# A change to a kernel

A Trainium2 kernel in raw Bass. Each change is traced through the code before it is run; then its result is given, and at the end why.

## The inputs

From the reference program:

~~~python
D_MODEL = 1024
BATCH = 1
SEQ = 1024
DEPTH = 1
N_MIXERS = 4
EPS = 1e-6
LN_EPS = 1e-5
CHUNK = 128
D_FF = 4 * D_MODEL
GM_WIDTH = 2 * D_MODEL
GM_GROUPS = 8
GM_GDIM = GM_WIDTH // GM_GROUPS
S5_WIDTH = D_MODEL
S5_GROUP = 16
S5_GROUPS = S5_WIDTH // S5_GROUP
S5_STATE = 64
S5_DT_MIN = 1e-3
S5_DT_MAX = 1e-1
RET_HEADS = max(4, D_MODEL // 256)
RET_DK = D_MODEL // RET_HEADS
RET_DV = 2 * RET_DK
RET_QD = RET_HEADS * RET_DK
RET_VD = RET_HEADS * RET_DV
ROPE_BASE = 10000.0
SC_WIDTH = D_MODEL
CONV_WIDTH = 3
kernel_name = "interleaved_hybrid_gmlp_s5_retnet_shortconv"
~~~

The reference program's inputs, by name, type and shape:

~~~text
x: float32 [1, 1024, 1024]
norm1_g: float32 [1, 1024]
norm2_g: float32 [1, 1024]
mlp_w1: float32 [1, 1024, 4096]
mlp_w2: float32 [1, 4096, 1024]
final_g: float32 [1024]
a_w_in: float32 [1, 1024, 4096]
a_ln_g: float32 [1, 2048]
a_ws: float32 [1, 8, 128, 128]
a_bs: float32 [1, 8, 128]
a_w_out: float32 [1, 2048, 1024]
b_w_in: float32 [0, 1024, 1024]
b_log_dt: float32 [0, 64]
b_a_re: float32 [0, 64, 64]
b_a_im: float32 [0, 64, 64]
b_b_re: float32 [0, 64, 64, 16]
b_b_im: float32 [0, 64, 64, 16]
b_c_re: float32 [0, 64, 16, 64]
b_c_im: float32 [0, 64, 16, 64]
b_d: float32 [0, 1024]
b_w_glu: float32 [0, 1024, 2048]
c_w_in: float32 [0, 1024, 6144]
c_gn_g: float32 [0, 2048]
c_w_out: float32 [0, 2048, 1024]
d_w_in: float32 [0, 1024, 3072]
d_conv_w: float32 [0, 3, 1, 1024]
d_w_out: float32 [0, 1024, 1024]
~~~

## The kernel

This version passes the check below. Parts that the changes do not touch are left out, as marked.

~~~python
from contextlib import ExitStack
import concourse.bass as bass
from concourse import mybir
F32 = mybir.dt.float32
F32R = mybir.dt.float32r
ALU = mybir.AluOpType
ACT = mybir.ActivationFunctionType
P = 128
T = 1024
D = 1024
W = 2 * D
F = 4 * D
GROUPS = 8
NB = 512
MT = T // P
KT = D // P
JT = W // P
BANKS = 8
QT = NB // P
EPS = 1e-6
LN_EPS = 1e-5
SINGLES = 8
DOUBLES = 3
SUMMED = [2, 3, 4, 5, 6, 7]
# ... lines 25 to 31 stand in the diff
CHAIN_START_DOUBLE = {0, 1, 5}
def kind(n):
    return "v" if n < 2 else "u" if n < 4 else "hid"
def slot(n, pos):
    return 7 * n + pos + (7 if n >= 4 else 0)
def slot_double(d, pos):
    return 28 + pos if d == 0 else 63 + 7 * (d - 1) + pos
def unit(n, pos, k):
    return 4 * (7 * n + pos) + k + (56 if n >= 4 else 0)
def unit_double(d, pos, k):
# ... lines 42 to 59 left out
def stored(s, n):
    return 16 * (SUMMED.index(n) + (0 if s in ("s1", "s2") and n > 3 else 1))
# ... lines 62 to 67 left out
def trunk(nc, x, norm1_g, norm2_g, mlp_w1, mlp_w2, final_g, a_w_in, a_ln_g, a_ws, a_bs, a_w_out, out):
# ... lines 69 to 75 left out
    with ExitStack() as ctx:
        def at(name, shape, offset, dt=F32):
            return nc.alloc_sbuf_tensor_at(name, shape, dt, offset=offset)
        def sem(name):
            return ctx.enter_context(nc.semaphore(name))
# ... lines 81 to 90 left out
        high = {s: at(f"{s}_high", [P, QT, NB], region(s), F32R) for s in REGIONS}
# ... lines 92 to 95 left out
        raw_a12 = at("raw_a12", [P, QT, NB], region("s4"))
        raw_s2 = at("raw_s2", [P, QT, NB], region("s4") + HALF)
        raw_s4 = at("raw_s4", [P, QT, NB], region("s4") + HALF)
        raw_s1 = at("raw_s1", [P, QT, NB], region("s1") + HALF)
        raw_a22 = at("raw_a22", [P, QT, NB], region("a22") + HALF)
        raw_of = {"a12": raw_a12, "s2": raw_s2, "s1": raw_s1, "s3": raw_s3, "s4": raw_s4, "a22": raw_a22}
        quad_a11 = at("quad_a11", [P, 4 * QT, P], region("a11"))
        quad_a21 = at("quad_a21", [P, 4 * QT, P], region("a22") + HALF)
        quad_a12 = at("quad_a12", [P, 4 * QT, P], region("s2"))
        quad_a22 = at("quad_a22", [P, 4 * QT, P], region("s1"))
        junk = at("junk", [P, 4, NB], region("s1"))
        junk_low = at("junk_low", [P, 4, NB], region("a22"))
# ... lines 108 to 112 left out
        pair_b11 = view(region("s2"), 2 * QT)
        pair_b12 = view(region("s3"), 2 * QT)
        pair_b22 = view(region("s4"), 2 * QT)
        pair_t2 = view(region("s1"), 2 * QT)
        left3 = view(region("a22"), QT)
# ... lines 118 to 122 left out
        pair_at = [ring_at, ring_at + HALF, region("a12"), region("a12") + HALF, region("s4")]
# ... lines 124 to 186 left out
            kb, fb = int(b[1]) - 1, int(b[2]) - 1
            if n < 4:
                c = (W + D * n if n < 2 else D * (n - 2)) + NB * fb
                return w_in_v[:, 4 * kb:4 * kb + 4, c:c + NB]
            kb = 1 - kb
            c = D * (n - 4) + NB * fb
            return w1_fours[:, kb, :, c:c + NB]
        def weight_double(d, h, b):
            kb, fb = int(b[1]) - 1, int(b[2]) - 1
            source, first = (w_out_v, 8 * h) if d == 0 else (w2_v, 16 * (d - 1) + 8 * h)
# ... lines 197 to 203 stand in the diff
        rows_landed = {b: sem(f"rows_landed_{b}") for b in BLOCKS}
        spare_landed = sem("spare_landed")
        v12_landed = sem("v12_landed")
        g1_landed = sem("g1_landed")
        gains_landed = sem("gains_landed")
        ws_landed = sem("ws_landed")
        bias_landed = sem("bias_landed")
        final_landed = sem("final_landed")
        g2_landed = sem("g2_landed")
        quads_landed = {b: sem(f"quads_landed_{b}") for b in ("a11", "a21", "a12", "a22")}
        pool_quads_landed = {b: sem(f"pool_quads_landed_{b}") for b in ("a21", "a12", "a22")}
# ... lines 215 to 227 left out
        combo_high = sem("combo_high")
# ... lines 229 to 269 left out
        def set_of(s):
            return range(4 * (s % 2), 4 * (s % 2) + 4)
        def chain_set(n):
            return set_of(slot(n, 0))
        def other_set(n):
            return set_of(slot(n, 1))
        def left_buffer(d, half):
            turn = half + (14 if d == 2 else 0)
            return turn % 3
        def left_index(d, half):
            b = left_buffer(d, half)
            if b == 2:
                return (region("a22") - BASE) // 2048
            return (q_at - BASE) // 2048 + 4 * ((0 if d == 0 else 2) + b)
        def right_index(pos):
            place = {0: "s2", 1: "s2", 2: "s1", 3: "s4", 4: "s3", 5: "s2", 6: "s1"}[pos]
# ... lines 286 to 295 left out
        Y_FINAL = {"c12": 3, "c22": 4, "c11": 5, "c21": 6}
# ... lines 297 to 304 left out
            return row.rearrange("p (h i) -> p h i", h=2)
        def result(bank):
            return ps[:, bank, :].rearrange("p (i h) -> p h i", h=2)
        def filled(eng, what, bank):
            eng.wait_ge(full[bank], fill[what, bank] + 1)
        def emptied(eng, what, bank):
            eng.wait_ge(drained[bank], fill[what, bank] + 1)
        def y_final(eng, blk):
            for bank in set_of(slot_double(0, Y_FINAL[blk])):
                emptied(eng, ("double", 0, Y_FINAL[blk]), bank)
# ... lines 315 to 321 stand in the diff
            if n == 0:
                return {"s2": k + 1, "s1": 5, "s4": 6}[s]
            return {"s3": 6 + k + 1, "s2": 10 + k + 1, "s1": 14 + k + 1, "s4": 18 + k + 1}[s]
        def u_scaled_count(n, blk):
            return 3 * (n - 2) + BLOCKS.index(blk) + 1
        block = ctx.enter_context(nc.Block())
        @block.tensor
        def _(pe):
            def begin_fill(what, bank):
                fill[what, bank] = fills[bank]
# ... lines 332 to 345 left out
            def single_unit(n, pos, k):
                s = S_SINGLE[pos]
                if n in (0, 4):
                    if s in STEPPED[n]:
# ... lines 350 to 354 left out
                for m in range(4):
                    bank = set_of(slot(n, pos))[m]
# ... lines 357 to 361 left out
                    if kind(n) == "v":
                        products(bank, high[s][:, k, c], low[s][:, k, c], ring_high[e][:, :], ring_low[e][:, :],
                                 start, stop, m == 0)
                    else:
                        products(bank, ring_high[e][:, c], ring_low[e][:, c], high[s][:, k, :], low[s][:, k, :],
                                 start, stop, m == 0)
            def first_unit():
                banks = set_of(slot(0, 0))
                rows_high, rows_low = high["a11"][:, 0, :], low["a11"][:, 0, :]
                pe.wait_ge(first_rounded, 1)
                pe.wait_ge(high_done, unit(0, 0, 0) + 1)
                for m in range(4):
                    begin_fill(("product", 0, 0), banks[m])
                    c = slice(m * P, (m + 1) * P)
                    mm = nc.tensor.matmul(ps[:, banks[m], :], rows_high[:, c], walked(ring_high[0][:, :]), start=True,
# ... lines 377 to 382 stand in the diff
                    nc.tensor.matmul(ps[:, banks[m], :], rows_low[:, c], walked(ring_high[0][:, :]), start=False,
                                     stop=False, skip_group_check=True)
                pe.wait_ge(low_done, unit(0, 0, 0) + 1)
                for m in range(4):
                    c = slice(m * P, (m + 1) * P)
                    nc.tensor.matmul(ps[:, banks[m], :], rows_high[:, c], walked(ring_low[0][:, :]), start=False,
                                     stop=False, skip_group_check=True)
            def double_unit(d, pos, k):
                pe.wait_ge(low_done, unit_double(d, pos, k) + 1)
                e = (k + 2) % 4
                left, right = (0, 1) if left_first(d, pos, k) else (1, 0)
                for m in range(4):
                    bank = set_of(slot_double(d, pos))[m]
# ... lines 396 to 401 left out
            def last_units():
                for m in range(4):
                    bank = set_of(slot_double(2, 6))[m]
# ... lines 405 to 424 left out
            def warm(count):
                for _ in range(count):
                    nc.tensor.matmul(ps[:, 0, 0:P], ident[:, :], ident[:, :], start=True, stop=True)
            def turn_g1():
                pe.wait_ge(g1_landed, 16)
                begin_fill("g1", 7)
                nc.tensor.transpose(ps[:, 7, 0:KT], g1_rows[:, :], ident[0:KT, 0:KT]).then_inc(full[7], 1)
            def turn_gains():
                pe.wait_ge(gains_landed, 16)
                bank = other_set(1)[1]
# ... lines 435 to 441 stand in the diff
                                             ident[:, :])
                tr.then_inc(full[4 + k], 1)
            def turn(blk, banks):
                tb, kb = int(blk[1]) - 1, int(blk[2]) - 1
                pe.wait_ge(x_landed[blk], 16)
                for k in range(4):
                    begin_fill(("turn", 0, blk), banks[k])
                    f = (4 * kb + k) * P
                    for c in range(4):
                        tr = nc.tensor.transpose(ps[:, banks[k], c * P:(c + 1) * P],
# ... lines 452 to 461 left out
            def single(n):
                for pos in range(7):
                    for k in range(4):
# ... lines 465 to 468 left out
                        if n == 0 and pos == 0 and k == 0:
                            first_turn(2)
                            first_turn(3)
                        if n == 0 and pos == 0 and k > 0:
                            turn({1: "a12", 2: "a21", 3: "a22"}[k], set_of(1))
# ... lines 474 to 476 left out
                        if pos == 4 and k == 1 and kind(n) == "u":
                            if n == 2:
                                for bank in other_set(1)[2:4]:
                                    emptied(pe, "ws", bank)
# ... lines 481 to 486 left out
                    mini(n, "c12")
            def double(d):
                for pos in range(7):
                    for k in range(4 if (d, pos) == (2, 6) else 8):
                        double_unit(d, pos, k)
                        if d == 0 and pos == 0 and k == 3:
                            mini(3, "c21")
            pe.wait_ge(ident_done, 1)
            warm(4)
# ... lines 496 to 503 stand in the diff
            for n in range(4, 8):
                single(n)
            double(1)
            double(2)
            last_units()
        @block.sync
        def _(sp):
            counts = {}
            def load(key, dst, src, signal, name):
# ... lines 513 to 538 left out
            def left_freed(d, half):
# ... lines 540 to 545 left out
                elif half == 2:
                    n = 3 if d == 0 else 7
                    filled(sp, ("product", n, 6), set_of(slot(n, 6))[3])
# ... lines 549 to 553 left out
            def block_ready(n, blk):
                if kind(n) == "u":
                    sp.wait_ge(gated, block_piece(n - 2, blk, 3))
                elif kind(n) == "v" and blk == "c21":
                    for bank in chain_set(n):
                        emptied(sp, ("product", n, 6), bank)
                else:
                    sp.wait_ge(acted, acted_count(n, blk, 3))
            def store_block(n, blk):
# ... lines 563 to 565 left out
                else:
                    store_sum(n, {"c11": "a11", "c22": "a22", "c12": "a12"}[blk], block_of[blk])
            def store_s(n, i):
                s, src = [("s3", spare[:, :, :]), ("s1", block_of["c21"]), ("s2", block_of["c22"]),
# ... lines 570 to 585 left out
            def single(n):
# ... lines 587 to 599 left out
                if kind(n) == "u":
                    if prev in SUMMED:
                        sp.wait_ge(sum_stored["s1"], stored("s1", prev))
# ... lines 603 to 614 left out
                if n in (3, 7):
                    filled(sp, ("product", n, 2), set_of(slot(n, 2))[3])
# ... lines 617 to 641 left out
                else:
# ... lines 643 to 645 left out
                    filled(sp, ("product", n, 4), set_of(slot(n, 4))[3])
# ... lines 647 to 654 left out
                else:
                    filled(sp, ("product", n, 5), set_of(slot(n, 5))[3])
# ... lines 657 to 671 left out
            def double(d):
# ... lines 673 to 675 left out
                if d < 2:
# ... lines 677 to 683 left out
                    sp.wait_ge(sum_stored["a11"], last)
# ... lines 685 to 704 left out
                    for blk, s in (("c22", "s2"), ("c21", "s1"), ("c12", "s4")):
# ... lines 706 to 749 left out
                if d == 0:
                    load_quads("a11", "c12", quad_a11)
# ... lines 752 to 757 left out
                if d == 0:
                    y_final(sp, "c22")
                    move_quads(sp, "a21", "c22", quad_a21, (0, 1))
# ... lines 761 to 764 left out
                if d == 0:
# ... lines 766 to 768 left out
                    move_quads(sp, "a12", "c11", quad_a12, (0, 1))
                    sp.wait_ge(quads_landed["a12"], 128)
                    sp.wait_ge(pool_quads_landed["a12"], 128)
                    sp.dma_start(y_of("c11"), block_of["c11"]).then_inc(y_stored["c11"], 16)
                    sp.wait_ge(low_done, unit_double(0, 6, 3) + 1)
                    load_sum("t2", "b12")
                    sp.wait_ge(low_done, unit_double(0, 6, 7) + 1)
                    load_weight(4, "b22")
                    y_final(sp, "c21")
                    sp.wait_ge(low_done, unit_double(0, 6, 7) + 1)
                    move_quads(sp, "a22", "c21", quad_a22, (0, 1))
                    sp.wait_ge(quads_landed["a22"], 128)
                    sp.wait_ge(pool_quads_landed["a22"], 128)
                    sp.wait_ge(low_done, unit(4, 0, 3) + 1)
                    load_sum("t3", "b11")
# ... lines 784 to 795 stand in the diff
            load_weight(0, "b12")
            sp.wait_ge(*landed["b21", 0])
            load_weight(0, "b22")
            sp.dma_start(ws_nat[:, :, :], ws_v).then_inc(ws_landed, 16)
            sp.dma_start(bias[:, :, :].rearrange("p g t -> p (g t)"),
                         a_bs.rearrange("a g t -> a (g t)").to_broadcast([P, GROUPS * P])).then_inc(bias_landed, 16)
            sp.dma_start(gain_rows[:, :], a_ln_g.rearrange("a (k p) -> (a k) p", p=P)).then_inc(gains_landed, 16)
            sp.dma_start(g2_fours[:, :, :], norm2_g.rearrange("a (h p j) -> p (a h) j", h=2, j=4)).then_inc(g2_landed, 16)
            for n in range(4):
                single(n)
# ... lines 806 to 819 left out
        def _(act):
# ... lines 821 to 830 left out
            def split_high(n, pos, k):
                if pos == 7:
                    n, pos = n + 1, 0
                u = unit(n, pos, k)
                if u == 0:
                    act.wait_ge(first_landed, 16)
                elif u == 1:
                    act.wait_ge(second_landed, 16)
                else:
                    right_ready(n, pos)
                if n == 4 and pos == 0 and k < 2:
                    act.wait_ge(unit_begun, done(unit_double(0, 6, 6)))
                elif n == 4 and pos == 0:
                    filled(act, ("double", 0, 6), set_of(slot_double(0, 6))[3])
                elif u >= 4 and k < 3:
                    act.wait_ge(unit_begun, done(u - 4))
                elif u >= 4:
                    before = (n, pos - 1) if pos else (n - 1, 6)
                    filled(act, ("product", *before), set_of(slot(*before))[3])
                nc.scalar.activation(ring_high[k][:, :], right_place(n, pos)[:, k, :], ACT.Copy)\
                  .then_inc(high_done, 1)
            def split_pair_high(d, pos, k):
# ... lines 853 to 865 left out
                if d < 2 and j < 2:
                    filled(act, ("product", last, 1), set_of(slot(last, 1))[3])
                elif d < 2 and j == 2:
                    act.wait_ge(unit_begun, done(u - 5))
                elif d < 2 and j == 3:
                    filled(act, ("product", last, 6), set_of(slot(last, 6))[3])
# ... lines 872 to 875 left out
                else:
                    before = (d, pos - 1) if pos else (d - 1, 6)
                    filled(act, ("double", *before), set_of(slot_double(*before))[3])
                nc.scalar.activation(pair_high[pair_entry(d, pos, k)][:, :, :], pair_of(d, pos, k), ACT.Copy)\
# ... lines 880 to 885 left out
            def evict_turned(blk, banks, steps=range(4)):
                dst = {"a11": raw_a11, "a12": raw_a12, "a21": raw_a21, "a22": raw_a22}[blk]
                kb = int(blk[2]) - 1
                for k in steps:
                    f = 4 * kb + k
                    filled(act, ("turn", 0, blk), banks[k])
                    if blk == "a11":
                        act.wait_ge(combo_low, k + 1)
                    nc.scalar.activation(dst[:, k, :], ps[:, banks[k], :], ACT.Copy, scale=g1[:, f:f + 1])\
                      .then_inc(drained[banks[k]], 1)
            def first_high(k):
                filled(act, ("turn", 0, "a11"), 4 + k)
                nc.scalar.activation(high["a11"][:, k, :], ps[:, 4 + k, :], ACT.Copy, scale=g1[:, k:k + 1])\
                  .then_inc(combo_high, 1)
            def scale_a11(steps):
                act.wait_ge(g2_landed, 16)
                for k in steps:
                    act.wait_ge(y_turned, k + 1)
                    nc.scalar.activation(raw_a11[:, k, :], raw_a11[:, k, :], ACT.Copy,
                                         scale=g2_fours[:, 1, k:k + 1]).then_inc(y_scaled, 1)
            def high_a11():
                for k in range(4):
                    act.wait_ge(y_scaled, k + 1)
                    nc.scalar.activation(high["a11"][:, k, :], raw_a11[:, k, :], ACT.Copy).then_inc(combo_high, 1)
            def high_turned(s, steps=range(4)):
                if s == "a12":
                    act.wait_ge(unit_begun, done(unit_double(0, 6, 5)))
                for k in steps:
                    act.wait_ge(y_turned, {"a12": 8, "a22": 12}[s] + k + 1)
                    nc.scalar.activation(high[s][:, k, :], raw_of[s][:, k, :], ACT.Copy,
                                         scale=g2_fours[:, 0, k:k + 1]).then_inc(combo_high, 1)
            def high_step(n, s, k):
# ... lines 918 to 926 stand in the diff
            def snap(n, i):
                pos, blk = [(0, "c11"), (2, "c12"), (3, "c22")][i]
                banks = set_of(slot(n, pos))
                if n in (1, 2):
                    act.wait_ge(v_stored[blk], 16 * n)
                    act.wait_ge(ln_counted, block_piece(n - 1, blk, 3))
                elif n == 4:
                    act.wait_ge(y_stored[blk], 16)
                elif n > 2:
                    act.wait_ge(s_summed, s_sum(n - 1, 0))
                    act.wait_ge(sum_stored[["a11", "s4", "s2"][i]], stored(["a11", "s4", "s2"][i], n - 1))
                for m in range(4):
                    filled(act, ("product", n, pos), banks[m])
                    nc.scalar.activation(halves(block_of[blk][:, m, :]), result(banks[m]), ACT.Copy,
                                         scale=-1.0 if n >= 4 and blk == "c12" else 1.0)\
                      .then_inc(drained[banks[m]], 1)
            def finished(n, blk, m):
                pos = {"c11": 1, "c22": 4, "c12": 5, "c21": 6}[blk]
                bank = set_of(slot(n, pos))[m]
# ... lines 946 to 948 left out
                emptied(act, ("product", n, pos), bank)
                return halves(block_of[blk][:, m, :])
            def activate(n, blk):
                banks = chain_set(n)
                if blk == "c21":
# ... lines 954 to 958 left out
                    elif n > 4:
                        act.wait_ge(sum_stored["s1"], stored("s1", n - 1))
# ... lines 961 to 968 left out
                if kind(n) == "u":
                    for m in range(4):
                        if blk == "c21":
                            emptied(act, ("product", n, 6), banks[m])
# ... lines 973 to 981 left out
                for m in range(4):
                    if blk == "c21":
                        emptied(act, ("product", n, 6), banks[m])
# ... lines 985 to 996 left out
            def square_rows(d, blk, sums, signal, steps=range(4)):
                tb, fb = int(blk[1]) - 1, int(blk[2]) - 1
                pos = Y_FINAL[blk]
                if blk == "c12":
                    act.wait_ge(sum_stored["s3"], 32 if d == 0 else 16 * len(SUMMED))
                for m in steps:
                    emptied(act, ("double", d, pos), set_of(slot_double(d, pos))[m])
                    nc.scalar.activation(spare[:, m, :], block_of[blk][:, m, :], ACT.Square,
                                         accum_out=sums[:, fb, 4 * tb + m:4 * tb + m + 1]).then_inc(signal, 1)
# ... lines 1006 to 1018 stand in the diff
                    for k in range(4):
                        split_high(4, 1, k)
                    snap(4, 0)
                    high_step(4, "s2", 0)
                    split_high(4, 2, 0)
                    high_step(4, "s2", 1)
                    split_high(4, 2, 1)
                    split_high(4, 2, 2)
                    high_step(4, "s2", 2)
                    split_high(4, 2, 3)
                    high_step(4, "s2", 3)
                    split_high(4, 3, 0)
                    high_step(4, "s1", 0)
                    split_high(4, 3, 1)
                    high_step(4, "s1", 1)
                    split_high(4, 3, 2)
                    snap(4, 1)
                    high_step(4, "s1", 2)
                    high_step(4, "s1", 3)
                    split_high(4, 3, 3)
                    high_combo(4, "s3")
                    split_high(4, 4, 0)
                    split_high(4, 4, 1)
                    activate(4, "c11")
                else:
                    if kind(n - 1) == "u":
                        normalise(n - 1, "c21")
                        split_high(n, 1, 0)
                        activate(n - 1, "c21")
                    else:
                        activate(n - 1, "c21")
                        split_high(n, 1, 0)
                    for k in range(1, 4):
                        split_high(n, 1, k)
                if n == 0:
                    for k in range(4):
                        high_step(0, "s2", k)
                if n != 4:
                    split_high(n, 2, 0)
                    split_high(n, 2, 1)
                    if n == 0:
                        square_x((0, 1, 2, 3), NB, D)
                    else:
                        snap(n, 0)
                    split_high(n, 2, 2)
                    split_high(n, 2, 3)
                    if n == 2:
                        act.wait_ge(ln_step, MT + 1)
                        nc.scalar.activation(ln_std[:, :], ln_ve[:, :], ACT.Sqrt).then_inc(ln_rooted, 1)
                    split_high(n, 3, 0)
                if n == 0:
                    act.wait_ge(x_squared, 8)
                    high_step(0, "s1", 0)
                    high_step(0, "s1", 1)
                    split_high(0, 3, 1)
                    high_step(0, "s1", 2)
                    high_step(0, "s1", 3)
                    high_combo(0, "s3")
                    split_high(0, 3, 2)
                    square_x((4, 5), 0, D)
                    square_x((6, 7), 0, D)
# ... lines 1080 to 1105 left out
                if n in (0, 4):
                    high_combo(n, "s4")
# ... lines 1108 to 1115 left out
                if n == 0:
                    high_combo(0, "a22")
                if n == 4:
                    high_turned("a22")
# ... lines 1120 to 1133 left out
            def double(d):
                for pos in range(7):
# ... lines 1136 to 1163 left out
                    for k in range(4):
# ... lines 1165 to 1170 left out
                        elif d == 0:
                            split_high(3, 7, k)
                            if k > 0:
                                high_turned("a12", {1: (0, 1), 2: (2,), 3: (3,)}[k])
            act.wait_ge(ident_done, 1)
            nc.scalar.activation(table_load[:, :], ident[:, 0:1], ACT.Sqrt)
            def square_x(steps, first, end):
                for m in steps:
                    if (m, first) in ((0, NB), (4, 0)):
                        act.wait_ge(x_landed["a12" if m == 0 else "a21"], 16)
                    if m == 4:
                        act.wait_ge(x_landed["a22"], 16)
                    half = first // NB
                    if m < 4:
                        blocks = slice(m, m + 1)
                        if half:
                            act.wait_ge(x_squared, m + 1)
                    else:
                        blocks = slice(2 * (m % 2), 2 * (m % 2) + 2)
                        if m > 5:
                            act.wait_ge(x_squared, m + 3)
                    nc.scalar.activation((junk if m < 4 else junk_low)[:, blocks, :], rows[:, m, first:end].rearrange("p (b f) -> p b f", f=NB),
                                         ACT.Square, accum_out=x_sq[:, half, m:m + 1]).then_inc(x_squared, 1)
            act.wait_ge(eps_set, 1)
            split_high(0, 0, 0)
# ... lines 1196 to 1206 stand in the diff
            for n in range(4, 8):
                single(n)
            double(1)
            double(2)
            def finish_b(m):
                act.wait_ge(o_multiplied, m + 1)
                act.wait_ge(o_step, 3 if m < 4 else m)
                nc.scalar.activation(rows[:, m, NB:], rows[:, m, NB:], ACT.Copy, scale=o_rstd[:, m:m + 1])\
                  .then_inc(o_done_b, 1)
            for m in range(4):
# ... lines 1217 to 1226 left out
        def _(dve):
            def s3_rows(k):
                filled(dve, ("turn", 0, "a21"), 4 + k)
                emptied(dve, ("turn", 0, "a11"), 4 + k)
                dve.wait_ge(gains_negated, 1)
                nc.vector.scalar_tensor_tensor(out=raw_s3[:, k, :], in0=ps[:, 4 + k, :], scalar=neg_g1[:, k:k + 1],
                                               in1=raw_a11[:, k, :], op0=ALU.mult, op1=ALU.add)\
                  .then_inc(drained[4 + k], 1)
            def scale_u(n, blk):
                pos, half = {"c11": 1, "c22": 4, "c12": 5}[blk], int(blk[1]) - 1
                for bank in set_of(slot(n, pos)):
                    emptied(dve, ("product", n, pos), bank)
# ... lines 1239 to 1309 left out
            def first_low(k):
                if k == 0:
                    dve.wait_ge(first_rounded, 1)
                else:
                    dve.wait_ge(combo_high, k)
                nc.vector.scalar_tensor_tensor(out=low["a11"][:, k, :], in0=ps[:, 4 + k, :], scalar=g1[:, k:k + 1],
                                               in1=high["a11"][:, k, :].bitcast(F32), op0=ALU.mult, op1=ALU.subtract)\
                  .then_inc(combo_low, 1)
            def low_a11(n, k):
                dve.wait_ge(combo_high, high_count(n, "a11", k))
                nc.vector.tensor_tensor(low["a11"][:, k, :], raw_a11[:, k, :], high["a11"][:, k, :].bitcast(F32),
                                        ALU.subtract).then_inc(combo_low, 1)
            def low_turned(s, steps=range(4)):
                for k in steps:
                    dve.wait_ge(combo_high, high_count(4, s, k))
                    nc.vector.scalar_tensor_tensor(out=low[s][:, k, :], in0=raw_of[s][:, k, :],
                                                   scalar=g2_fours[:, 0, k:k + 1],
                                                   in1=high[s][:, k, :].bitcast(F32), op0=ALU.mult, op1=ALU.subtract)\
                      .then_inc(combo_low, 1)
            def low_step(n, s, k):
                dve.wait_ge(combo_high, high_count(n, s, k))
                nc.vector.tensor_tensor(low[s][:, k, :], raw_of[s][:, k, :], high[s][:, k, :].bitcast(F32),
                                        ALU.subtract).then_inc(combo_low, 1)
            def low_combo(n, s):
                dve.wait_ge(combo_high, high_count(n, s))
                nc.vector.tensor_tensor(low[s][:, :, :], raw_of[s][:, :, :], high[s][:, :, :].bitcast(F32),
                                        ALU.subtract).then_inc(combo_low, 1)
            def turn_y(blk, steps=range(4)):
                src, dst = {"a11": (quad_a11, raw_a11), "a21": (quad_a21, raw_a21), "a12": (quad_a12, raw_a12),
                            "a22": (quad_a22, raw_a22)}[blk]
                dve.wait_ge(quads_landed[blk], 64 if blk == "a11" else 128)
                if blk != "a11":
                    dve.wait_ge(pool_quads_landed[blk], 128)
                dve.wait_ge(low_done, unit_double(0, 3 if blk == "a12" else 4, 7) + 1)
                for j in steps:
                    nc.vector.transpose(dst[:, j, :], src[:, :, j:P:4]).then_inc(y_turned, 1)
            def s2_step(k):
                emptied(dve, ("turn", 0, "a22"), set_of(1)[k])
                emptied(dve, ("turn", 0, "a21"), set_of(1)[k])
                nc.vector.tensor_tensor(raw_s2[:, k, :], raw_a22[:, k, :], raw_s3[:, k, :], ALU.subtract)\
                  .then_inc(combo_sum, 1)
            def sum_combo(n, s):
                if s == "s1":
                    dve.wait_ge(combo_sum, combo_sum_count(n, "s2"))
                    args = raw_s1[:, :, :], raw_s2[:, :, :], raw_a11[:, :, :], ALU.add
                else:
                    dve.wait_ge(combo_sum, combo_sum_count(n, "s1"))
                    args = raw_s4[:, :, :], raw_a12[:, :, :], raw_s2[:, :, :], ALU.subtract
                nc.vector.tensor_tensor(*args).then_inc(combo_sum, 1)
            def sum_turned(s, steps=range(4)):
                for k in steps:
# ... lines 1361 to 1365 left out
                    elif s == "s2":
# ... lines 1367 to 1369 left out
                    else:
                        dve.wait_ge(combo_sum, combo_sum_count(4, "s1"))
                        out, left, gain, right, op = raw_s4, raw_a12, g2_fours[:, 0, :], raw_s2, ALU.add
                    nc.vector.scalar_tensor_tensor(out=out[:, k, :], in0=left[:, k, :], scalar=gain[:, k:k + 1],
                                                   in1=right[:, k, :], op0=ALU.mult, op1=op).then_inc(combo_sum, 1)
            def add_block(n, blk, steps=range(4)):
# ... lines 1376 to 1379 left out
                for m in steps:
                    bank = set_of(slot(n, pos))[m]
                    emptied(dve, ("product", n, kept), set_of(slot(n, kept))[m])
# ... lines 1383 to 1389 left out
            def add_rows(d, pos, steps=range(4)):
                blk = ADD_TO[pos]
                tb = int(blk[1]) - 1
                before = {3: (d, 2), 4: (d, 1), 5: (d, 0)}.get(pos)
                if before is None and d < 2:
                    dve.wait_ge(*landed["rows", d, blk])
                elif before is None:
                    before = d - 1, Y_FINAL[blk]
                for m in steps:
                    bank = set_of(slot_double(d, pos))[m]
                    filled(dve, ("double", d, pos), bank)
                    if before:
                        emptied(dve, ("double", *before), set_of(slot_double(*before))[m])
# ... lines 1403 to 1409 left out
            def count_v(n, blk):
                tb, fb = int(blk[1]) - 1, int(blk[2]) - 1
                for m in range(4):
                    if blk == "c21":
                        emptied(dve, ("product", n, 6), chain_set(n)[m])
# ... lines 1415 to 1432 left out
            def gate_product(n, blk, m):
# ... lines 1434 to 1439 left out
                emptied(dve, ("mini", n, blk), bank)
# ... lines 1441 to 1453 left out
            def sum_s(n, i):
# ... lines 1455 to 1474 left out
                elif i == 2:
                    dve.wait_ge(sum_stored["a22"], 16 * (last + 1))
                    dve.wait_ge(s_summed, s_sum(n, 0))
                    args = c["c22"], c["c22"], spare[:, :, :], ALU.subtract
                else:
                    dve.wait_ge(sum_stored["a12"], 16 * (last + 1))
                    dve.wait_ge(s_summed, s_sum(n, 2))
                    s2 = left3[:, :, :] if n == 3 else c["c22"]
                    args = c["c12"], c["c12"], s2, ALU.subtract
                nc.vector.tensor_tensor(*args).then_inc(s_summed, 1)
            def sum_s1(k):
                dve.wait_ge(combo_sum, combo_sum_count(4, "s2", k))
                nc.vector.tensor_tensor(raw_s1[:, k, :], raw_s2[:, k, :], raw_a11[:, k, :], ALU.add)\
                  .then_inc(combo_sum, 1)
            def turned_products():
                low_turned("a12", [0])
                split_low(4, 1, 0)
                low_turned("a12", [1])
                split_low(4, 1, 1)
                sum_turned("s3", [2, 3])
                low_turned("a12", [2])
                split_low(4, 1, 2)
                turn_y("a22", [0])
                sum_turned("s2", [0])
                low_turned("a12", [3])
                split_low(4, 1, 3)
                low_step(4, "s2", 0)
                turn_y("a22", [1])
                sum_turned("s2", [1])
                split_low(4, 2, 0)
                low_step(4, "s2", 1)
                turn_y("a22", [2])
                sum_turned("s2", [2])
                split_low(4, 2, 1)
                split_low(4, 2, 2)
                low_step(4, "s2", 2)
                turn_y("a22", [3])
                sum_turned("s2", [3])
                split_low(4, 2, 3)
                low_step(4, "s2", 3)
# ... lines 1515 to 1517 left out
                low_step(4, "s1", 0)
                add_block(4, "c11", [1, 2, 3])
                sum_s1(1)
                split_low(4, 3, 1)
                low_step(4, "s1", 1)
                sum_s1(2)
                sum_s1(3)
                low_step(4, "s1", 2)
                split_low(4, 3, 2)
                low_step(4, "s1", 3)
                split_low(4, 3, 3)
            def single(n):
# ... lines 1530 to 1543 stand in the diff
                    turned_products()
                else:
                    split_low(n, 1, 0)
                    sum_t(n, 0)
                    split_low(n, 1, 1)
                    if kind(prev) == "u":
                        gate(prev, "c21")
                    split_low(n, 1, 2)
                    split_low(n, 1, 3)
                if n != 4:
                    sum_t(n, 1)
                    if n == 0:
# ... lines 1556 to 1566 stand in the diff
                    if summed:
                        sum_s(prev, 1)
                    split_low(n, 2, 2)
                    if summed:
                        sum_s(prev, 2)
                    split_low(n, 2, 3)
                if n in (1, 2):
                    count_v(prev, "c21")
                if n == 2:
                    dve.wait_ge(ln_counted, 32)
# ... lines 1577 to 1586 left out
                if n != 4:
                    add_block(n, "c11")
                    split_low(n, 3, 0)
                    if n == 0:
                        low_step(0, "s1", 0)
                        low_step(0, "s1", 1)
# ... lines 1593 to 1595 left out
                if n == 0:
                    low_step(0, "s1", 2)
                    low_step(0, "s1", 3)
                    low_combo(0, "s3")
# ... lines 1600 to 1629 left out
                if n == 4:
                    low_combo(4, "s3")
# ... lines 1632 to 1644 left out
                if kind(n) == "u":
                    for kept in (2, 3):
                        for bank in set_of(slot(n, kept)):
                            emptied(dve, ("product", n, kept), bank)
# ... lines 1649 to 1651 left out
                if n in (0, 4):
                    low_combo(n, "s4")
# ... lines 1654 to 1669 left out
                else:
# ... lines 1671 to 1676 left out
                    if n == 0:
                        low_combo(0, "a22")
                    if n == 4:
                        low_turned("a22")
# ... lines 1681 to 1695 left out
            def double(d):
# ... lines 1697 to 1734 left out
                for pos in range(1, 7):
# ... lines 1736 to 1749 left out
                    if d == 0 and pos == 6:
                        turn_y("a21", [2])
                        low_a11(4, 2)
                        low_a11(4, 3)
                    for k in range(4, 8):
# ... lines 1755 to 1760 left out
                        if d == 0 and pos == 5 and k < 7:
                            turn_y("a11", [k - 3])
                        if d == 0 and pos == 5 and k == 7:
                            turn_y("a21", [0])
                        if d == 0 and pos == 6 and k == 4:
                            turn_y("a21", [3])
                        if d == 0 and pos == 6 and k == 5:
                            sum_turned("s3", [0, 1])
                        if d == 0 and pos == 6 and k > 5:
                            turn_y("a12", [k - 6])
# ... lines 1771 to 1778 left out
                    for k in range(4):
                        if d == 0 and pos in (4, 5) and k == 3:
                            add_rows(0, pos)
                        if pos == 6 and d == 0 and k == 2:
                            add_rows(0, 6)
                            turn_y("a12", [2])
                        if pos == 6 and d == 0 and k == 3:
                            turn_y("a12", [3])
                        if pos < 6 or d == 1:
# ... lines 1788 to 1792 left out
                            if (d, pos, k) == (0, 4, 2):
                                turn_y("a11", [0])
# ... lines 1795 to 1797 left out
                            if (d, pos, k) == (0, 5, 1):
                                turn_y("a21", [1])
# ... lines 1800 to 1811 left out
                nc.vector.scalar_tensor_tensor(out=rows[:, m, 0:NB], in0=rows[:, m, 0:NB], scalar=o_rstd[:, m:m + 1],
                                               in1=final_b[:, 0:NB], op0=ALU.mult, op1=ALU.mult).then_inc(o_done, 1)
            filled(dve, "g1", 7)
            nc.vector.tensor_scalar(neg_g1[:, :], ps[:, 7, 0:KT], -1.0, None, ALU.mult).then_inc(gains_negated, 1)
            nc.vector.tensor_copy(gains[:, 0:KT], ps[:, 7, 0:KT]).then_inc(drained[7], 1)
            emptied(dve, "g1", 7)
            filled(dve, ("turn", 0, "a11"), 4)
            nc.vector.tensor_scalar(high["a11"][:, 0, :], ps[:, 4, :], g1[:, 0:1], None, ALU.mult)\
              .then_inc(first_rounded, 1)
            first_low(0)
# ... lines 1822 to 1831 stand in the diff
            for n in range(4, 8):
                single(n)
            double(1)
            double(2)
            finish_a(1)
            finish_a(2)
            add_rows(2, 6, [0])
            finish_a(3)
            for i, m in enumerate((4, 5, 6, 7)):
                dve.wait_ge(o_rooted, m - 2)
# ... lines 1842 to 1849 left out
        def _(pool):
# ... lines 1851 to 1875 left out
            move_quads(nc.gpsimd, "a21", "c22", quad_a21, (2, 3), pool_quads_landed)
            pool.wait_ge(low_done, unit_double(0, 5, 7) + 1)
            y_final(pool, "c11")
            move_quads(nc.gpsimd, "a12", "c11", quad_a12, (2, 3), pool_quads_landed)
            pool.wait_ge(low_done, unit_double(0, 6, 7) + 1)
            y_final(pool, "c21")
            move_quads(nc.gpsimd, "a22", "c21", quad_a22, (2, 3), pool_quads_landed)
# ... lines 1883 to 1903 left out
~~~

## The check

Each version is built for the chip and then run in the instruction-level simulator with its race detector on. The run must end, and the outputs must be finite and agree with the reference within bounds. A version can fail by a data race, a semaphore race, a deadlock, NaN or inf, wrong values, a read of memory that it has not written, or a refusal by the build. The simulator fills memory that was never written with NaN and refuses most reads of bytes that still belong to an earlier tile.

## Change 1, to the kernel above

~~~diff
--- before.py
+++ after.py
@@ -25,7 +25,7 @@
 S_SINGLE = ["a11", "a12", "s2", "s1", "s3", "s4", "a22"]
 S_DOUBLE = ["a11", "s1", "s2", "s4", "s3", "a12", "a22"]
 COMBOS = ["a12", "s2", "s1", "s3", "s4", "a22"]
-STEPPED = {0: ["a11", "s2", "s1"], 4: ["a11", "a12", "s2", "s1", "a22"]}
+STEPPED = {0: ["a11", "a12", "s2", "s1"], 4: ["a11", "a12", "s2", "s1", "a22"]}
 REGIONS = ["a11", "a12", "a22", "s2", "s3", "s4", "s1"]
 BLOCKS = ["c11", "c22", "c12", "c21"]
 CHAIN_START = {0, 1, 3}
@@ -197,7 +197,7 @@
             return source[:, first + 4 * kb:first + 4 * kb + 4, NB * fb:NB * (fb + 1)]
         def summed_of(d, h):
             return (2, 4, 6)[d] + h
-        x_landed = {b: sem(f"x_landed_{b}") for b in ("a11_left", "a11_right", "a12", "a21", "a22")}
+        x_landed = {b: sem(f"x_landed_{b}") for b in ("a11_first", "a11_second", "a11_right", "a12", "a21", "a22")}
         quarter_landed = [sem(f"quarter_landed{i}") for i in range(4)]
         pair_landed = {(b, h): sem(f"pair_landed_{b}_{h}") for b in ("b11", "b12", "b22") for h in range(2)}
         left3_landed = sem("left3_landed")
@@ -315,7 +315,7 @@
         def combo_count(n, s, k=3):
             before = ["a11"] + COMBOS
             before = sum(4 if b in STEPPED[n] else 1 for b in before[:before.index(s)])
-            return (16 if n == 4 else 0) + before + (k if s in STEPPED[n] else 0) + 1
+            return (19 if n == 4 else 0) + before + (k if s in STEPPED[n] else 0) + 1
         def high_count(n, s, k=3):
             return combo_count(n, s, k) - 1
         def combo_sum_count(n, s, k=3):
@@ -377,6 +377,7 @@
                                           stop=False, skip_group_check=True)
                     if m == 0:
                         mm.then_inc(unit_begun, 1)
+                first_turn(1)
                 pe.wait_ge(combo_low, 1)
                 for m in range(4):
                     c = slice(m * P, (m + 1) * P)
@@ -435,7 +436,7 @@
                 begin_fill("gains", bank)
                 nc.tensor.transpose(ps[:, bank, 0:JT], gain_rows[:, :], ident[0:JT, 0:JT]).then_inc(full[bank], 1)
             def first_turn(k):
-                pe.wait_ge(x_landed["a11_left" if k < 2 else "a11_right"], 16)
+                pe.wait_ge(x_landed[["a11_first", "a11_second", "a11_right", "a11_right"][k]], 16)
                 begin_fill(("turn", 0, "a11"), 4 + k)
                 for c in range(4):
                     tr = nc.tensor.transpose(ps[:, 4 + k, c * P:(c + 1) * P], rows[:, c, k * P:(k + 1) * P],
@@ -496,8 +497,7 @@
             turn_g1()
             warm(2)
             first_turn(0)
-            first_turn(1)
-            warm(2)
+            warm(3)
             for n in range(4):
                 single(n)
             double(0)
@@ -784,12 +784,13 @@
                     sp.dma_start(y_of("c21"), block_of["c21"]).then_inc(y_stored["c21"], 16)
             def load_x(blk, t, f, width):
                 sp.dma_start(rows[:, t:t + 4, f:f + width], x_v[:, t:t + 4, f:f + width]).then_inc(x_landed[blk], 16)
-            load_x("a11_left", 0, 0, NB // 2)
+            load_x("a11_first", 0, 0, P)
             sp.dma_start(quarter[0][:, 0:1, :], weight(0, "b11")[:, 0:1, :]).then_inc(first_landed, 16)
-            load_x("a11_right", 0, NB // 2, NB // 2)
+            load_x("a11_second", 0, P, P)
             sp.dma_start(quarter[0][:, 1:2, :], weight(0, "b11")[:, 1:2, :]).then_inc(second_landed, 16)
+            load_x("a11_right", 0, 2 * P, 2 * P)
+            load_x("a12", 0, NB, NB)
             load(("b11", 0), quarter[0][:, 2:4, :], weight(0, "b11")[:, 2:4, :], quarter_landed[0], "quarter0")
-            load_x("a12", 0, NB, NB)
             load_x("a21", 4, 0, NB)
             load_weight(0, "b21")
             load_x("a22", 4, NB, NB)
@@ -918,9 +919,9 @@
                 act.wait_ge(combo_sum, combo_sum_count(n, s, k))
                 nc.scalar.activation(high[s][:, k, :], raw_of[s][:, k, :], ACT.Copy).then_inc(combo_high, 1)
             def high_combo(n, s):
-                if s in ("a12", "a22"):
+                if s == "a22":
                     for bank in set_of(1):
-                        emptied(act, ("turn", 0, s), bank)
+                        emptied(act, ("turn", 0, "a22"), bank)
                 else:
                     act.wait_ge(combo_sum, combo_sum_count(n, "s1" if (n, s) == (0, "s3") else s))
                 nc.scalar.activation(high[s][:, :, :], raw_of[s][:, :, :], ACT.Copy).then_inc(combo_high, 1)
@@ -1006,13 +1007,16 @@
             def single(n):
                 if n == 0:
                     evict_turned("a12", set_of(1))
-                    high_combo(0, "a12")
+                    for k in range(4):
+                        emptied(act, ("turn", 0, "a12"), set_of(1)[k])
+                        nc.scalar.activation(high["a12"][:, k, :], raw_a12[:, k, :], ACT.Copy).then_inc(combo_high, 1)
                     split_high(0, 1, 0)
                     split_high(0, 1, 1)
-                    square_x((0, 1, 2, 3), 0, NB)
                     split_high(0, 1, 2)
+                    square_x((0,), 0, NB)
                     split_high(0, 1, 3)
                     evict_turned("a22", set_of(1))
+                    square_x((1, 2, 3), 0, NB)
                     act.wait_ge(x_squared, 4)
                     snap(0, 0)
                 elif n == 4:
@@ -1196,11 +1200,11 @@
             emptied(act, "g1", 7)
             first_high(1)
             split_high(0, 0, 1)
-            split_high(0, 0, 2)
             first_high(2)
-            split_high(0, 0, 3)
             first_high(3)
             evict_turned("a11", set_of(1))
+            split_high(0, 0, 2)
+            split_high(0, 0, 3)
             for n in range(4):
                 single(n)
             double(0)
@@ -1530,14 +1534,19 @@
                 prev = n - 1 if n not in (0, 4) else -1
                 summed = prev in SUMMED
                 if n == 0:
-                    low_combo(0, "a12")
-                    for k in range(4):
-                        s3_rows(k)
+                    low_step(0, "a12", 0)
+                    s3_rows(0)
+                    low_step(0, "a12", 1)
+                    s3_rows(1)
+                    low_step(0, "a12", 2)
+                    s3_rows(2)
                     split_low(0, 1, 0)
+                    s3_rows(3)
+                    low_step(0, "a12", 3)
                     split_low(0, 1, 1)
                     split_low(0, 1, 2)
-                    for k in range(4):
-                        s2_step(k)
+                    s2_step(0)
+                    s2_step(1)
                     split_low(0, 1, 3)
                     sum_t(0, 0)
                 elif n == 4:
@@ -1556,11 +1565,13 @@
                         low_step(0, "s2", 0)
                     split_low(n, 2, 0)
                     if n == 0:
+                        s2_step(2)
                         low_step(0, "s2", 1)
                     if summed:
                         sum_s(prev, 0)
                     split_low(n, 2, 1)
                     if n == 0:
+                        s2_step(3)
                         low_step(0, "s2", 2)
                         low_step(0, "s2", 3)
                         sum_combo(0, "s1")
@@ -1822,10 +1833,10 @@
             split_low(0, 0, 0)
             first_low(1)
             split_low(0, 0, 1)
+            first_low(2)
+            first_low(3)
             split_low(0, 0, 2)
-            first_low(2)
             split_low(0, 0, 3)
-            first_low(3)
             for n in range(4):
                 single(n)
             double(0)
~~~

### Trace

1. Hunks in order.
 - `STEPPED[0]` gains "a12", which touches the `combo_high` and `combo_low` counts.
 - `x_landed` gets `a11_first` and `a11_second` in place of `a11_left`, one more semaphore.
 - `combo_count` base for n = 4 goes from 16 to 19.
 - `first_unit` now calls `first_turn(1)` (bank 5) before its `combo_low` wait.
 - `first_turn` picks one of three landings.
 - PE preamble: `first_turn(1)` removed, `warm(3)` on bank 0.
 - SP: x loads split at columns 0, 128 and 256, and the a12 load is placed before quarter0's.
 - ACT `high_combo`: a12 branch dropped.
 - ACT `single(0)`: four a12 high steps, squares moved.
 - ACT preamble: `split_high(0,0,2)` and `(0,0,3)` after `evict_turned("a11")`.
 - DVE `single(0)`: a12 low steps interleaved with `s3_rows`; `s2_step(0)` and `s2_step(1)` before `split_low(0,1,3)`.
 - DVE position 2: `s2_step(2)` after `split_low(n,2,0)`, `s2_step(3)` after `split_low(n,2,1)`.
 - DVE preamble: `first_low(2)` and `first_low(3)` moved up.

2. Counts. For n = 0 the order is a11, a12, s2, s1, s3, s4, a22. The new sum is 4+4+4+4+1+1+1 = 19, against 16 before. `combo_low` gets four `first_low`, four a12 `low_step`, and so on, 19 in all. `combo_high` is one less, because the k = 0 high of a11 signals `first_rounded`: 18. `high_count(4,"a11",0)` = 19+0+0+1-1 = 19, the first increment after 18. For a12, `high_count(0,"a12",k)` = 4+k, and ACT's a12 steps bring `combo_high` from 3 to 4, 5, 6, 7. The counts agree.

3. Loads. `first_turn(k)` reads `rows[:, c, k*P:(k+1)*P]` for c = 0..3. `a11_first` covers columns 0..127, `a11_second` 128..255, and `a11_right` starts at 256 with width 256, so it ends at 511. Each k waits for the semaphore of its own columns. `square_x` over 0..511 has no wait of its own for a11. ACT has met `filled` on banks 4 to 7 of turn a11 by then, and PE raised those only after all three landings. Closed.

4. Does moving `first_turn(1)` into `first_unit` close a cycle? PE waits `first_rounded` (DVE after bank 4's turn, still in the preamble) and `high_done` 1 (ACT `split_high(0,0,0)`). It then turns into bank 5, which needs only `a11_second`. `combo_low` 1 comes from `first_low(0)`, which needs `first_rounded`. `low_done` 1 comes from `split_low(0,0,0)`, issued before `first_low(1)`. ACT's `first_high(1)` waits for bank 5, which PE fills without needing it. Banks 0-3 hold the products and bank 5 the turn, so no accumulation group shares a bank. No cycle.

5. Preambles of ACT and DVE.
 - ACT: `first_high(1)`, `split_high(0,0,1)`, `first_high(2)`, `first_high(3)`, `evict_turned("a11")`, which waits `combo_low` 1..4, then splits 2 and 3.
 - DVE: `first_low(1)`, `split_low(0,0,1)`, `first_low(2)`, `first_low(3)`, then splits 2 and 3.
 - `first_low(3)` needs `combo_high` 3, from `first_high(3)`, which precedes the eviction. Had `split_low(0,0,2)` stayed ahead of `first_low(2)`, ACT's eviction would have waited for itself; the new order puts it after `first_low(3)`. PE's turn of a12 waits for drained banks 4-7, which the eviction gives. Closed.

6. DVE `single(0)`, position 1. `low_step(0,"a12",k)` waits `combo_high` 4+k, which ACT raises before `split_high(0,1,0)`. `s3_rows(k)` needs the a21 turn in bank 4+k, drained of a12 by ACT first. `s3_rows(3)` now stands after `split_low(0,1,0)`. That split needs ACT's `split_high(0,1,0)`, whose wait is `unit_begun` for unit 0. Neither needs the turn of a22, which the bank 7 drain holds. `s2_step(0)` and `s2_step(1)` need `emptied` turn a22 in banks 4 and 5. ACT evicts a22 after `split_high(0,1,3)`, which waits for the full product of position 0, and PE finishes that before the a22 turn. These pass; `combo_sum` stands at 2.

7. Position 2: when does `combo_sum` reach 3? DVE order after `s2_step(1)`: `split_low(0,1,3)`, `sum_t(0,0)`, `sum_t(0,1)`, `low_step(0,"s2",0)`, `split_low(0,2,0)`, `s2_step(2)`, `low_step(0,"s2",1)`, `split_low(0,2,1)`, `s2_step(3)`. So increment 3 stands behind `split_low(0,2,0)`, and increment 4 behind `split_low(0,2,1)`.

8. ACT order there, unaltered by the diff: "if n == 0: for k in range(4): high_step(0, "s2", k)", and only then "if n != 4: split_high(n, 2, 0)". `high_step` begins with `act.wait_ge(combo_sum, combo_sum_count(n, s, k))`, and for n = 0 that is k+1. For k = 0 and 1 the wait is met by 1 and 2. For k = 2 it asks for 3.

9. Could DVE reach `s2_step(2)` without ACT's `split_high(0,2,0)`? The body of `split_low` is left out. It forms the low part of a right operand against `ring_high[0]`, as the printed low functions do against their high tile after a wait. `ring_high[0]` for unit (0,2,0) is written by ACT's `split_high(0,2,0)`, which signals `high_done`. PE waits on `low_done` and not on `high_done` in `double_unit`, so the low split has to follow the high one. With that wait (`high_done` at `unit(0,2,0)` + 1 = 9) DVE stands still at `split_low(0,2,0)`.

10. The cycle: ACT at `high_step(0,"s2",2)` waits `combo_sum` >= 3. DVE raises it in `s2_step(2)`, behind `split_low(0,2,0)`. That waits for `split_high(0,2,0)`, which ACT issues after `high_step(0,"s2",3)`. The Trainium skill describes the ACT and DVE queues as strict FIFO, so neither passes its wait. No other instruction raises `combo_sum` before then: `sum_combo(0,"s1")` comes after `s2_step(3)`, and `s3_rows` signals `drained` only. Before the change all four `s2_step` stood before `split_low(0,1,3)`, so 4 was reached first.

11. Remaining places. `square_x` writes `junk` at region s1, before ACT's s1 high steps, and `raw_s1` lies at + HALF. The `x_squared` count still reaches 4 before the `snap` wait. `high_combo` for a22 keeps its banks. None of these fails earlier; a race before the stall is not shown by the printed lines.

12. Weighing: the counts, loads and preambles close. The cycle of step 10 is met on every schedule, in the first single product. ACT stops with `combo_sum` at 2, DVE before `split_low(0,2,0)`, and PE and SP starve behind them. The forecast is a deadlock.

Verdict before the run: it deadlocks (chance of passing: 3 in 100).

### Result

The version deadlocked.

~~~text
DeadlockException: Deadlock detected!
simulate(): machine quiescent with 9 timeline(s) still parked — deadlock:
  Core 0: DVE waits for ACT, ACT waits for DVE.
  Core 0: DVE is stuck at I-8714 (TensorTensor, kernel.py:1262): high_done (Sem173) is 8 and must be >= 9. ACT I-6455 (Activation, kernel.py:851) would add 1, but comes 3 instructions after I-6450, where ACT is stuck; 383 more instructions would add to it.
  Core 0: ACT is stuck at I-6450 (Activation, kernel.py:920): combo_sum (Sem178) is 2 and must be >= 3. DVE I-8717 (TensorTensor, kernel.py:1353) would add 1, but comes 2 instructions after I-8714, where DVE is stuck; 19 more instructions would add to it.
  Core 0: PE is stuck at I-351 (EventSemaphore, just before kernel.py:337): low_done (Sem174) is 8 and must be >= 9. DVE I-8714 (TensorTensor, kernel.py:1262) would add 1, but DVE is stuck at it; 383 more instructions would add to it.
  Core 0: PL is stuck at I-10797 (TensorScalarAffineSelect, kernel.py:1870): t_summed (Sem179) is 2 and must be >= 4. DVE I-8764 (TensorTensor, kernel.py:1294) would add 1, but comes 28 instructions after I-8714, where DVE is stuck; 49 more instructions would add to it.
  Core 0: SP is stuck at I-5878 (DMACopy, kernel.py:515): low_done (Sem174) is 8 and must be >= 16. DVE I-8714 (TensorTensor, kernel.py:1262) would add 1, but DVE is stuck 
~~~

## Trying a fix

Step 10 found this cycle: ACT at line 920 has `combo_sum` 2 of 3, and DVE at line 1262 has `high_done` 8 of 9. ACT must issue each split before the s2 high step whose sum follows that split on DVE; this keeps the new DVE order.

~~~diff
--- before.py
+++ after.py
@@ -1056,10 +1056,13 @@
                         split_high(n, 1, k)
                 if n == 0:
-                    for k in range(4):
+                    for k in range(2):
                         high_step(0, "s2", k)
                 if n != 4:
                     split_high(n, 2, 0)
+                    if n == 0:
+                        high_step(0, "s2", 2)
                     split_high(n, 2, 1)
                     if n == 0:
+                        high_step(0, "s2", 3)
                         square_x((0, 1, 2, 3), NB, D)
                     else:
~~~

`split_high(0,2,0)` raises `high_done` to 9, DVE passes its split and raises `combo_sum` to 3, and the second split releases 4 in the same way. The four s2 high steps keep their order, so the counts do not move. The splits wait on `unit_begun` for units of position 1, whose low parts DVE has already made. The risk is a second fault behind the stall, such as a fixed count or a race in a left-out line; it weighs little against a pass. Chance of passing: 87 in 100.

The patched version passed the check.

The run confirms that the s2 cycle is gone and that the forecast's risks, a fixed count or a race in a left-out line, did not appear; the patched version was not run on a chip. The patch cures the fault and gives up no part of the change. ACT only issues the first two position 2 splits earlier among the same four high steps. The run shows no other place to mend.

## Why change 1 failed

An engine that waits for a count must already have issued everything of its own that the other engine needs before it can raise that count. This follows from the code's waits and from the Trainium skill, by which the ScalarE and VectorE queues are strict FIFO. Before the change all four `s2_step` calls stood before `split_low(0,1,3)`, so no wait of an s2 `high_step` depended on a position 2 split. A chip would hang likewise (not run).

The trace in hindsight. Steps 7 to 10 decided it, and they hold. Step 9 rested on the left-out body of `split_low`; the message settles it. Step 6 rested on left-out lines for PE's order of product and turns; the counts reached show that this part was passed. The bases recount as step 2 has them, 4+4+4+4+1+1+1 = 19. Step 11 named no second fault, and the run of the patched version shows none.

To carry over. When increments of a counting semaphore are moved later on one in-order engine, list the other engines' waits for each value and check that none stands, on its own engine, ahead of an instruction on which the moved increment now depends.
